# A change to a kernel

A Trainium2 kernel in Tile. Each change is traced through the code before it is run; then its result is given, and at the end why.

## The inputs

From the reference program:

~~~python
D_MODEL = 1024
BATCH = 1
SEQ = 512
DEPTH = 2
HGRN_WIDTH = D_MODEL // 2
HGRN_HEAD_DIM = 128
HGRN_HEADS = HGRN_WIDTH // HGRN_HEAD_DIM
HGRN_CHUNK = 64
HGRN_PROJ = 4 * HGRN_WIDTH
RWKV_WIDTH = D_MODEL // 2
RWKV_HEAD_DIM = 64
RWKV_HEADS = RWKV_WIDTH // RWKV_HEAD_DIM
RWKV_DECAY_LORA = 64
RWKV_AAA_LORA = 64
RWKV_GATE_LORA = 128
RWKV_LN_EPS = 64e-5
RWKV_PROJ = 3 * RWKV_WIDTH + RWKV_DECAY_LORA + RWKV_AAA_LORA + RWKV_GATE_LORA
AR_PROJ = HGRN_PROJ + RWKV_PROJ
ATTN_HEADS = 8
ATTN_HEAD_DIM = D_MODEL // ATTN_HEADS
MOBA_BLOCK = 256
MOBA_TOPK = 3
MOBA_QCHUNK = 64
ROPE_THETA = 10000.0
D_FF = 4 * D_MODEL
PLE_DIM = 256
N_EVEN = (DEPTH + 1) // 2
N_ODD = DEPTH // 2
NORM_EPS = 1e-6
kernel_name = 'hybrid_hgrn2_rwkv7_moba_trunk'
_drawn_inputs = setup_inputs
def setup_inputs(seed: int = 0) -> dict:
    key = jax.random.key(seed)
    ks = iter(jax.random.split(key, 40))
    def normal(shape, scale):
        return jax.random.normal(next(ks), shape, jnp.float32) * scale
    def gain(shape):
        return 1.0 + normal(shape, 0.05)
    D = D_MODEL
    mix_w = HGRN_WIDTH + RWKV_WIDTH
    return {
        'x': normal((BATCH, SEQ, D), 1.0),
        'p': normal((DEPTH, BATCH, SEQ, PLE_DIM), 1.0),
        'attn_norm': gain((DEPTH, D)),
        'mlp_norm': gain((DEPTH, D)),
        'w_in_ar': normal((N_EVEN, D, AR_PROJ), D ** -0.5),
        'w_out_ar': normal((N_EVEN, mix_w, D), mix_w ** -0.5),
        'hgrn_lb': normal((DEPTH + 1, HGRN_WIDTH), 0.5),
        'hgrn_onorm': gain((N_EVEN, HGRN_WIDTH)),
        'rwkv_mu': jax.random.uniform(next(ks), (N_EVEN, RWKV_PROJ), jnp.float32),
        'rwkv_w0': jax.random.uniform(next(ks), (N_EVEN, RWKV_WIDTH), jnp.float32, -3.0, 1.0),
        'rwkv_w2': normal((N_EVEN, RWKV_DECAY_LORA, RWKV_WIDTH), 0.1 * RWKV_DECAY_LORA ** -0.5),
        'rwkv_a0': normal((N_EVEN, RWKV_WIDTH), 0.5),
        'rwkv_a2': normal((N_EVEN, RWKV_AAA_LORA, RWKV_WIDTH), 0.1 * RWKV_AAA_LORA ** -0.5),
        'rwkv_g2': normal((N_EVEN, RWKV_GATE_LORA, RWKV_WIDTH), RWKV_GATE_LORA ** -0.5),
        'rwkv_kk': 0.85 + normal((N_EVEN, RWKV_WIDTH), 0.05),
        'rwkv_ka': 1.0 + normal((N_EVEN, RWKV_WIDTH), 0.05),
        'rwkv_rk': normal((N_EVEN, RWKV_WIDTH), 0.1),
        'rwkv_ln_w': gain((N_EVEN, RWKV_WIDTH)),
        'rwkv_ln_b': normal((N_EVEN, RWKV_WIDTH), 0.02),
        'w_qkv': normal((N_ODD, D, 3 * D), D ** -0.5),
        'w_o_attn': normal((N_ODD, D, D), D ** -0.5),
        'q_norm': gain((N_ODD, ATTN_HEAD_DIM)),
        'k_norm': gain((N_ODD, ATTN_HEAD_DIM)),
        'w_up': normal((DEPTH, D, D_FF), D ** -0.5),
        'w_down': normal((DEPTH, D_FF, D), D_FF ** -0.5),
        'ple_proj': normal((DEPTH, PLE_DIM, D), PLE_DIM ** -0.5),
        'ple_norm': gain((DEPTH, D)),
        'ple_gate': normal((DEPTH, D, D), D ** -0.5),
    }
def setup_inputs(seed=0):
    import zlib
    import numpy as np
    out = dict(_drawn_inputs(seed))
    spreads = {}
    factors = {'hgrn_lb': 3.842,
     'hgrn_onorm': 2.952,
     'rwkv_w2': 8.0,
     'rwkv_a2': 4.176,
     'rwkv_kk': 8.0,
     'rwkv_ka': 3.068,
     'rwkv_ln_w': 3.198,
     'rwkv_ln_b': 7.805,
     'q_norm': 8.0,
     'k_norm': 8.0,
     'ple_norm': 2.725}
    for name, (base, spread) in spreads.items():
        noise = np.random.default_rng([zlib.crc32(name.encode()), seed]).standard_normal(out[name].shape)
        drawn = base * np.exp(spread * noise) if base else spread * noise
        out[name] = jnp.asarray(drawn.astype(out[name].dtype))
    for name, factor in factors.items():
        out[name] = (out[name] * factor).astype(out[name].dtype)
    return out
~~~

## The kernel

This version passes the check below. Parts that the changes do not touch are left out, as marked.

~~~python
import math
from contextlib import ExitStack
import ml_dtypes
import numpy as np
import concourse.bass as bass
import concourse.tile as tile
from concourse import mybir
from concourse._compat import with_exitstack
F32 = mybir.dt.float32
F32R = mybir.dt.float32r
F16 = mybir.dt.float16
BF16 = mybir.dt.bfloat16
I32 = mybir.dt.int32
U8 = mybir.dt.uint8
AF = mybir.ActivationFunctionType
OP = mybir.AluOpType
AX = mybir.AxisListType
PSUM = bass.MemoryType.PSUM
WU = 1024
EB = 4
WB, WSEQ = (3, 4), "BBA"
HB = 6
FD = (3, 3)
ND = (2, 2)
PD = 1
ORDER = "AFHBCO"
R0, R1 = 1.5, 1.5
OFS = 300
P = 128
S = 512
D = 1024
NJ = S // P
KAPPA = math.exp(-0.5)
EPS = 1e-6
LN_EPS = 64e-5
TINY = 2.0 ** -60
MAGIC = float(0x5F3759DF)
VEC = {}
# ... lines 39 to 44 left out
NVEC = _off
CST = {}
# ... lines 47 to 51 left out
NCST = _off
NKEEP = CST["causal"][0]
def host_constants():
    c = np.zeros((P, NCST), np.float32)
    def put(name, a):
        o, n = CST[name]
        c[:, o:o + n] = a.reshape(P, n)
    i = np.arange(P)
    s, t = i[:, None], i[None, :]
    same = (s // 64) == (t // 64)
# ... lines 62 to 65 left out
    for h in (1, 2, 4, 8, 16, 32, 64):
        lev.append(((s // (2 * h)) == (t // (2 * h))) & ((s // h) % 2 == 0) & ((t // h) % 2 == 1))
    lev += [m.T for m in lev[:6]] + [(s // 4 == t // 4) & (s <= t)]
    lev = np.stack(lev, 1).astype(np.uint8).reshape(P, 14 * P).view(np.int32)
# ... lines 70 to 75 left out
    put("hsel", ((s // 64) == np.arange(2)[None, :]).astype(np.float32))
    half = 64
    inv = np.power(np.float32(10000.0), -np.arange(half, dtype=np.float32) / np.float32(half)).astype(np.float32)
    ang = (np.arange(S, dtype=np.float32)[None, :] * inv[:, None]).astype(np.float32)
    cos, sin = np.cos(ang).astype(np.float32), np.sin(ang).astype(np.float32)
    rope = np.stack([np.concatenate([cos, cos], 0), np.concatenate([sin, -sin], 0)], 1)
    return c, lev, seg, np.ascontiguousarray(rope.astype(np.float32))
N_IN, N_QKV = 30, 24
W_ORDER = ([("in", c) for c in range(N_IN)] + [("ple0", c) for c in range(2)] + [("out", c) for c in range(8)]
# ... lines 85 to 87 left out
NW = len(W_ORDER)
WI = {(nm, h): 4 * g + h for g, nm in enumerate("qfigrkv") for h in range(4)}
WI["l", 0], WI["l", 1] = 28, 29
W_INDEX = {n: i for i, n in enumerate(W_ORDER)}
NG = 8
def mlp_order():
    seq = [("u", 0)]
    for g in range(1, NG):
        seq += [("u", g), ("d", g - 1)]
    return seq + [("d", NG - 1)]
def host_weights(inp):
    def tiles(w):
        k, n = w.shape
        c = WU * P // k
        return w.reshape(k // P, P, n // c, c).transpose(2, 1, 0, 3).reshape(n // c, P, WU)
    out = np.empty((NW, P, WU), np.float32)
    def put(name, blocks):
        for c, b in enumerate(blocks):
            out[W_INDEX[(name, c)]] = b
# ... lines 107 to 115 left out
    for l in range(2):
# ... lines 117 to 121 left out
        for kind, b in mlp_order():
            seq += [up[4 * b + c] if kind == "u" else dn[b][c] for c in range(4)]
        put(f"mlp{l}", seq)
    return out
def host_vectors(inp):
    v = np.zeros((P, NVEC), np.float32)
    def put(name, a):
        o, n = VEC[name]
        v[:, o:o + n] = a.reshape(n, P).T
# ... lines 131 to 140 left out
    put("kn", inp["k_norm"][0])
    lora = np.zeros((P, 3, S), np.float32)
    lora[:64, 0] = inp["rwkv_w2"][0]
    lora[64:, 1] = inp["rwkv_a2"][0]
    lora[:, 2] = inp["rwkv_g2"][0]
    return v, lora
@with_exitstack
def trunk(ctx, tc, wts, xT, pT, vecs, lora, cst, lev, seg, rope, out, upto="all", dbg=None, mode=None):
    nc = tc.nc
    V, A, G, T = nc.vector, nc.scalar, nc.gpsimd, nc.tensor
    const = ctx.enter_context(tc.tile_pool(name="const", bufs=1))
    small = ctx.enter_context(tc.tile_pool(name="small", bufs=4))
    nrm = ctx.enter_context(tc.tile_pool(name="nrm", bufs=1))
    pj = ctx.enter_context(tc.tile_pool(name="pj", bufs=2, space=PSUM))
    pmh = ctx.enter_context(tc.tile_pool(name="pmh", bufs=2, space=PSUM))
    pmr = ctx.enter_context(tc.tile_pool(name="pmr", bufs=4, space=PSUM))
    xp = ctx.enter_context(tc.tile_pool(name="xp", bufs=1))
    x = [xp.tile([P, S], F32, name=f"x{k}") for k in range(8)]
    vec = const.tile([P, NVEC], F32, name="vec")
    cs = const.tile([P, NKEEP], F32, name="cs")
    nc.gpsimd.dma_start(cs, cst[:, :NKEEP])
    def vcol(name, i=0, t=None):
        o, _ = VEC[name]
        return (vec if t is None else t)[:, o + i:o + i + 1]
    def cc(name):
        o, n = CST[name]
        return cs[:, o:o + n]
    ident = cc("ident")
    vech = const.tile([P, NVEC], F32, name="vech")
    ones = const.tile([P, 1], F32, name="ones")
    V.memset(ones, 1.0)
    warm = const.tile([P, 1], F32, name="warm")
    A.activation(warm, ones, AF.Exp)
    id16 = const.tile([P, P], F16, name="id16")
    def dump(name, t):
        if dbg is not None and name in dbg:
            nc.sync.dma_start(dbg[name], t)
    W = {"n": 0}
    def wnext(name, c):
        i = W_INDEX[(name, c)]
        parts = []
        u = WU // 2
        for z in range(2):
            sets = W["sets"]
            rp, sp = sets[W["n"] % len(sets)]
            W["n"] += 1
            raw = rp.tile([P, u], F32, name="wr")
            nc.sync.dma_start(raw, wts[i, :, z * u:z * u + u])
            hi = sp.tile([P, u], F32R, name="whi")
            lo = sp.tile([P, u], F32R, name="wlo")
            A.copy(hi, raw)
            V.tensor_sub(lo, raw, hi.bitcast(F32))
            parts.append((hi, lo))
        return parts
    RING = {None: "pj", pj: "pj", pmr: "pmr", pmh: "pmh"}
    def mm3(ps, wh, wl, xh, xl, first, last):
        T.matmul(ps, wh, xh, start=first, stop=False)
        T.matmul(ps, wh, xl, start=False, stop=False)
        T.matmul(ps, wl, xh, start=False, stop=last)
    def gemm(w, acts, evac, nk=8, ring=None, cols=slice(0, S)):
        width = WU // nk
        ntile = width // P
        per = nk // len(w)
        for m in range(ntile):
            ps = (ring or pj).tile([P, S], F32, name=RING[ring])
            for k in range(nk):
                hi, lo = w[k // per]
                o = (k % per) * width + m * P
                mm3(ps[:, cols], hi[:, o:o + P], lo[:, o:o + P], acts[k][0][:, cols], acts[k][1][:, cols],
                    k == 0, k == nk - 1)
            evac(m, ps)
    def rsqrt(m, n, tag):
        y = small.tile([P, n], F32, name=f"rs_{tag}")
        a = small.tile([P, n], F32, name=f"ra_{tag}")
        V.tensor_scalar(a.bitcast(I32), m.bitcast(I32), 1, None, op0=OP.logical_shift_right)
        V.tensor_scalar(y.bitcast(I32), a.bitcast(I32), -1.0, MAGIC, op0=OP.mult, op1=OP.add)
        for _ in range(3):
            V.tensor_mul(a, y, y)
            V.scalar_tensor_tensor(a, a, -0.5, m, op0=OP.mult, op1=OP.mult)
            V.scalar_tensor_tensor(y, a, 1.5, y, op0=OP.add, op1=OP.mult)
        return y
    def split(pool, src, tag, scale=None):
        kw = {"bufs": 4} if tag == "os" else {}
        h = pool.tile([P, S], F32R, name=tag, **kw)
        l = pool.tile([P, S], F32R, name=tag, **kw)
        if scale is None:
            A.copy(h, src)
            V.tensor_sub(l, src, h.bitcast(F32))
        else:
            A.activation(h, src, AF.Copy, scale=scale)
            V.scalar_tensor_tensor(l, src, scale, h.bitcast(F32), op0=OP.mult, op1=OP.subtract)
        return h, l
    class Stats:
        def __init__(self, pool, tag, cols=1):
            self.n, self.cols, self.i = 1, cols, 0
            self.ps = pool.tile([P, 512], F32, name=tag)
        def add(self, sq, rhs):
            for j in range(NJ):
                T.matmul(self.ps[:, j * self.cols:(j + 1) * self.cols], sq[:, j * P:(j + 1) * P], rhs,
                         start=(self.i == 0 and j == 0), stop=(self.i == self.n - 1),
                         skip_group_check=True)
            self.i += 1
        def rs(self, scale, eps, tag, floor=None):
            c = NJ * self.cols
            m = small.tile([P, c], F32, name=f"m_{tag}")
            if floor is None:
                V.tensor_scalar(m, self.ps[:, :c], scale, eps, op0=OP.mult, op1=OP.add)
            else:
                V.tensor_scalar(m, self.ps[:, :c], floor, None, op0=OP.max)
            return rsqrt(m, c, tag)
    class NormAcc:
        def __init__(self, ring):
            self.ring, self.t = ring, None
        def add(self, src, eng="act"):
            sq = nrm.tile([P, S], F32, name="acc") if self.t is None else self.ring()
            if eng == "act":
                A.activation(sq, src, AF.Square)
            else:
                V.tensor_mul(sq, src, src)
            if self.t is None:
                self.t = sq
            else:
                G.tensor_add(self.t, self.t, sq)
        def rs(self, tag):
            st = Stats(pmh, "pmh")
            st.add(self.t, ones)
            return st.rs(1.0 / D, EPS, tag)
    def bcast_rows(rt, cols, pool, tag):
        ps = pool.tile([P, S], F32, name=tag)
        if cols > 1:
            full = nrm.tile([P, S], F32, name="bc")
            V.tensor_copy(full.rearrange("p (c w) -> p c w", w=P // cols),
                          rt[:, :, None].to_broadcast([P, NJ * cols, P // cols]))
        for j in range(NJ):
            lhs = full[:, j * P:(j + 1) * P] if cols > 1 else rt[:, j:j + 1].to_broadcast([P, P])
            T.transpose(ps[:, j * P:(j + 1) * P], lhs, ident)
        return ps
    def norm_finish(st, tag):
        return norm_rows(st.rs(tag))
    def norm_rows(rt):
        ps = bcast_rows(rt, 1, pmh, "pmh")
        rb = nrm.tile([P, S], F32, name="rb")
        A.copy(rb, ps)
        return rt, rb
    def weave(main, side, ratio):
        acc = 0.0
        for _ in main:
            yield
            acc += ratio
            while acc >= 1:
                acc -= 1
                if next(side, 0) is None:
                    yield
        for _ in side:
            yield
    def chain(*gens):
        for g_ in gens:
            yield from g_
    def layer0_mixer(actp):
        ph = ExitStack()
        mp = ph.enter_context(tc.tile_pool(name="mp", bufs=1))
        ex = ph.enter_context(tc.tile_pool(name="ex", bufs=2))
        def E(name="e", bufs=EB, shape=None, dt=F32):
            return ex.tile(shape or [P, S], dt, name=name, bufs=bufs)
        def Hh():
            return ex.tile([P, S], F32, name="h", bufs=HB)
        nc.sync.dma_start(vec, vecs)
        for k in range(2):
            nc.sync.dma_start(x[k], xT[:, k, :])
        first = wnext("in", WI["l", 0])
        for k in range(2, 8):
            nc.sync.dma_start(x[k], xT[:, k, :])
        xs = []
        st = NormAcc(E)
        for k in range(8):
            xs.append(split(actp, x[k], "act", vcol("an0", k)))
            st.add(x[k], "act" if k % 2 else "dve")
        rt, rb = norm_finish(st, "n")
        m32 = mp.tile([P, 14 * P // 4], I32, name="m32")
        sg32 = mp.tile([P, S], I32, name="sg32")
        nc.gpsimd.dma_start(sg32, seg)
        nc.gpsimd.dma_start(m32, lev)
        m8 = m32.bitcast(U8).rearrange("p (l t) -> p l t", t=P)
        sg2 = sg32.bitcast(BF16)
        s64, s128 = sg2[:, :S], sg2[:, S:]
        V.tensor_scalar(vech, vec, 0.5, None, op0=OP.mult)
        o, n = VEC["mu"]
        mu1 = mp.tile([P, n], F32, name="mu1")
        V.tensor_scalar(mu1, vec[:, o:o + n], -1.0, 1.0, op0=OP.mult, op1=OP.add)
        o, n = VEC["ka"]
        kah = mp.tile([P, n], F32, name="kah")
# ... lines 332 to 334 left out
        def mixed(mi, ps, name):
            u = E("u", 1)
            V.tensor_mul(u, ps, rb)
            r = E(name, 1) if name != "e" else E()
            A.activation(r, u, AF.Copy, scale=mu1[:, mi:mi + 1])
            V.scalar_tensor_tensor(r[:, 1:], u[:, :S - 1], vcol("mu", mi), r[:, 1:], op0=OP.mult, op1=OP.add)
            return r
        lwa = mp.tile([P, S], F32, name="lwa")
        sg = mp.tile([P, S], F32, name="sg")
        def lora_evac(i, ps):
            r = mixed(12 + i, ps, "e")
            if i == 0:
                A.activation(lwa[:64], r[:64], AF.Tanh)
                V.tensor_copy(lwa[64:], r[64:])
            else:
                th = E()
                A.activation(th, r, AF.Tanh, scale=0.5)
                G.tensor_scalar(sg, th, 0.5, 0.5, op0=OP.mult, op1=OP.add)
        BH = mp.tile([P, 2, 4, P], F32, name="BH")
        NAs = [mp.tile([P, 2, 2, 2, P], F32, name=f"NA{i}") for i in range(2)]
        KAs = mp.tile([P, 2, 2, 2, P], F32, name="KA")
        BZ = [mp.tile([P, 2, 2, 2, P], F32, name=f"BZ{i}") for i in range(2)]
        GB = mp.tile([P, 4, P], F32, name="GB")
        SB = mp.tile([P, 9, P], F32, name="SB")
        PP = mp.tile([P, 4, P], F16, name="PP")
        for t in (BH, KAs, *NAs, *BZ, GB, SB, PP):
            G.memset(t, 0.0)
        hs = [slice(0, 64), slice(64, 128)]
        def c8(t):
            return t.rearrange("p (c t) -> p c t", t=64)
        def j4(t):
            return t.rearrange("p (j t) -> p j t", t=P)
        def four(lhs, rhs):
            ps = pmr.tile([P, S], F32, name="pmr")
            for i in range(4):
                T.matmul(ps[:, i * P:i * P + P], lhs(i), rhs(i), start=True, stop=True)
            return ps.rearrange("p (i t) -> p i t", i=4)
        o_b = {}
        pre_, un = {}, {}
        def pre(hp, r, k, v):
            lw = E("lw", 2, [P, 3, P])
            nc.gpsimd.dma_start(lw, lora[:, :, hp * P:hp * P + P])
            ps = pmr.tile([P, S], F32, name="pmr")
            T.matmul(ps, lw[:, 0, :], lwa, start=True, stop=True)
            th = E()
            A.activation(th, ps, AF.Tanh, bias=vcol("w0", hp, vech), scale=0.5)
            G.tensor_scalar(th, th, 0.5, 0.5, op0=OP.mult, op1=OP.add)
            yield
            kk = E()
            A.activation(kk, k, AF.Copy, scale=vcol("kk", hp))
            sq = E()
            A.activation(sq, kk, AF.Square)
            yield
            st = Stats(pmr, "pmr", 2)
            st.add(sq, cc("hsel"))
            rk = st.rs(None, None, "kk", floor=1e-24)
            yield
            ps = pmr.tile([P, S], F32, name="pmr")
            T.matmul(ps, lw[:, 1, :], lwa, start=True, stop=True)
            bh = E("bh", 1)
            A.activation(bh, ps, AF.Tanh, bias=vcol("a0", hp, vech), scale=0.5)
            yield
            kh = E("kh", 1)
            G.tensor_scalar(kh, bh, vcol("ka", hp, vech), kah[:, hp:hp + 1], op0=OP.mult, op1=OP.add)
            G.tensor_mul(kh, kh, k)
            pi = E()
            V.tensor_tensor_scan(pi, s64, th, 0.0, op0=OP.mult, op1=OP.add)
            pd = E("pd", 1, [P, 8, 65])
            G.memset(pd[:, :, 0:1], 1.0)
            A.activation(pd[:, :, 1:], c8(pi), AF.Exp, scale=-KAPPA)
            A.activation(pi, pi, AF.Exp, scale=KAPPA)
            dl = small.tile([P, 8], F32, name="dl", bufs=2)
            G.tensor_copy(dl, pd[:, :, 64])
            yield
            ps = bcast_rows(rk, 2, pmr, "pmr")
            V.tensor_mul(kk, kk, ps)
            yield
            bo = E("bo", 2)
            V.scalar_tensor_tensor(bo, r, vcol("rk", hp), kh, op0=OP.mult, op1=OP.mult)
            ar = E("ar", 2, [P, 2, S])
            al, rh_ = ar[:, 0, :], ar[:, 1, :]
            G.tensor_tensor(c8(rh_), c8(r), pd[:, :, 1:65], op=OP.mult)
            yield
            G.tensor_tensor(c8(al), c8(kk), pd[:, :, 0:64], op=OP.mult)
            V.tensor_scalar(bh, bh, -0.5, -0.5, op0=OP.mult, op1=OP.add)
            V.tensor_mul(bh, bh, kk)
            V.tensor_mul(bh, bh, pi)
            yield
            ps = pmr.tile([P, S], F32, name="pmr")
            T.matmul(ps, cc("bones"), bo, start=True, stop=True)
            V.tensor_mul(bo, v, ps)
            V.tensor_mul(kh, kh, pi)
            pre_[hp] = (lw, bh, kh, ar, rh_, bo, dl, v, E("y", 2))
            yield
        pk = [(a, h) for a in range(2) for h in range(2)]
        def p1(hp, g):
            lw, bh, kh, ar, rh_, bo, dl, v, y = pre_[hp]
            gs = slice(g * 256, g * 256 + 256)
            NA, KA, TOK = NAs[g], KAs, []
            un[hp, g] = (NA, TOK)
            for n, (src, dst) in enumerate(((bh, NA), (kh, KA))):
                for h in range(2):
                    A.copy(BH[hs[h], n, :, hs[h]], src[hs[h], gs].rearrange("p (c t) -> p c t", t=64))
                ps = pmr.tile([P, S], F32, name="pmr")
                for c_ in range(4):
                    o = g * 256 + c_ * 64
                    T.matmul(ps[:, c_ * P:c_ * P + P].rearrange("p (x t) -> p x t", x=2), BH[:, n, c_, :],
                             ar[:, :, o:o + 64], start=True, stop=True)
                pv = ps.rearrange("p (a c x t) -> p a c x t", a=2, c=2, x=2)
                for h in range(2):
                    for c_ in range(2):
                        V.tensor_tensor(dst[hs[c_], :, h, :, hs[c_]], pv[hs[h], :, c_, :, :],
                                        tri[hs[h], None, :, :].to_broadcast([64, 2, 2, 64]), op=OP.mult)
                yield
            for a in range(2):
                j = 2 * g + a
                js = slice(j * P, j * P + P)
                ps = pmr.tile([P, S], F32, name="pmr")
# ... lines 453 to 455 left out
                pv = ps.rearrange("p (x f) -> p x f", x=4)
                A.copy(t[:, 0:2, :], pv[:, 0:2, :])
                for c_ in range(2):
                    A.copy(BZ[g][hs[c_], a, :, c_, :], pv[hs[c_], 2:4, :])
                TOK.append(t)
                yield
            ps = pmr.tile([P, S], F32, name="pmr")
            for i, (a, h) in enumerate(pk):
                T.matmul(ps[:, i * 64:i * 64 + 64], KA[:, a, h, 0, :], TOK[a][:, 1, hs[h]], start=True, stop=True)
            for a in range(2):
                A.copy(TOK[a][:, 2, :], ps[:, a * P:a * P + P])
            yield
            ps = pmr.tile([P, S], F32, name="pmr")
            for i, (a, h) in enumerate(pk):
                T.matmul(ps[hs[h], a * P:a * P + P], TOK[a][:, 1, hs[h]], KA[:, a, h, 1, :], start=True, stop=True)
            A.copy(y[:, gs], ps[:, :256])
            yield
        def p2(hp, g):
            NA, TOK = un[hp, g]
# ... lines 475 to 477 left out
            X = E("X", 1, [P, 4, P], F16)
            XT = E("XT", 1, [P, 4, P], F16)
# ... lines 480 to 483 left out
            for l in range(1, 6):
                H = 1 << l
                def lo(t):
                    return t.rearrange("p i (n u) -> p i n u", u=2 * H)[:, :, :, :H]
                def hi(t):
                    return t.rearrange("p i (n u) -> p i n u", u=2 * H)[:, :, :, H:]
                def mask(i, half):
                    m = half(m8[:, i:i + 1, :])
                    return m.to_broadcast([P, 4, 64 // H, H])
                def half4(lhs, rhs):
                    ps = pmr.tile([P, S], F32, name="pmr")
                    pv = ps[:, :256].rearrange("p (i n u) -> p i n u", i=4, u=H)
                    for i in range(4):
                        T.matmul(pv[:, i], lhs[:, i, :], rhs[:, i], start=True, stop=True)
                    return pv
# ... lines 499 to 505 left out
            ps = pmr.tile([P, S], F32, name="pmr")
# ... lines 507 to 512 left out
            ps = pmr.tile([P, S], F32, name="pmr")
# ... lines 514 to 518 left out
            ps = pmr.tile([P, S], F32, name="pmr")
# ... lines 520 to 522 left out
            MU = E("MU", 2, [P, 2, 2, P])
# ... lines 524 to 527 left out
        def p3(hp, g):
            lw, bh, kh, ar, rh_, bo, dl, v, y = pre_[hp]
            NA, TOK, MU = un.pop((hp, g))
            gs = slice(g * 256, g * 256 + 256)
            HS = E("HS", 1, [P, 4, 64])
            for a in range(2):
                bz = BZ[g][:, a]
                ps = pmr.tile([P, S], F32, name="pmr")
# ... lines 536 to 549 left out
            def inner():
                ps = pmr.tile([P, S], F32, name="pmr")
                for i, (a, h) in enumerate(pk):
                    T.matmul(ps[hs[h], a * P:a * P + P], MU[:, a, 0, hs[h]], NA[:, a, h, 1, :], start=True, stop=True)
                V.tensor_add(rh_[:, gs], rh_[:, gs], ps[:, :256])
                yield
                ps = pmr.tile([P, S], F32, name="pmr")
                for i, (a, h) in enumerate(pk):
                    T.matmul(ps[hs[h], a * P:a * P + P], MU[:, a, 1, hs[h]], NA[:, a, h, 1, :], start=True, stop=True)
                V.tensor_add(y[:, gs], y[:, gs], ps[:, :256])
                yield
            def states():
                for c_ in range(4 * g, 4 * g + 4):
# ... lines 563 to 568 left out
                    ps = pmr.tile([P, S], F32, name="pmr")
# ... lines 570 to 575 left out
            ps = pmr.tile([P, S], F32, name="pmr")
# ... lines 577 to 583 left out
        def tail(hp):
            lw, bh, kh, ar, rh_, bo, dl, v, y = pre_.pop(hp)
            dump(f"y{hp}", y)
            ps = pmr.tile([P, S], F32, name="pmr")
# ... lines 588 to 603 left out
            ps = pmr.tile([P, S], F32, name="pmr")
# ... lines 605 to 609 left out
        def run(*gens):
            with tc.high_priority(offset=OFS):
                for g_ in gens:
                    for _ in g_:
                        pass
        KS = [mp.tile([P, S], F32, name=f"KS{i}") for i in range(2)]
# ... lines 616 to 618 left out
        def hgrn(h, q, ff, iv, gproj):
            vt = E("vt", 1, [P, NJ, P])
            ps = pmh.tile([P, S], F32, name="pmh")
# ... lines 622 to 636 left out
            def w4(t):
                return t.rearrange("p (n t) -> p n t", t=4)
# ... lines 639 to 644 left out
            ps = pmh.tile([P, S], F32, name="pmh")
# ... lines 646 to 649 left out
            for l in range(2, 7):
                H = 1 << l
# ... lines 652 to 654 left out
                def w(t):
                    return t.rearrange("p (n t) -> p n t", t=2 * H)
# ... lines 657 to 662 left out
                ps = pmh.tile([P, S], F32, name="pmh")
                for j in range(NJ):
                    js = slice(j * P, j * P + P)
                    T.matmul(ps[:, j * 64:j * 64 + 64], ks[:, js], qs[:, j * 64:j * 64 + 64], start=True, stop=True)
                def hi(t):
                    return t.rearrange("p i (n u) -> p i n u", u=2 * H)[:, :, :, H:]
                V.copy_predicated(hi(at), hi(m8[:, l:l + 1, :]).to_broadcast([P, NJ, 64 // H, H]),
# ... lines 670 to 675 left out
            eb = small.tile([P, NJ], F32, name="eb")
            V.tensor_copy(eb, b[:, P - 1::P])
            V.tensor_mul(q, b, q)
            ps = pmh.tile([P, S], F32, name="pmh")
# ... lines 680 to 683 left out
            ps = pmh.tile([P, S], F32, name="pmh")
# ... lines 685 to 691 left out
            ps = pmh.tile([P, S], F32, name="pmh")
# ... lines 693 to 705 left out
            V.scalar_tensor_tensor(o, o, vcol("on", h), ps, op0=OP.mult, op1=OP.mult)
# ... lines 707 to 713 left out
        acc, xg = NormAcc(E), []
        def proj(c, evac, w=None, ring=None):
            gemm(w or wnext("in", c), xs, lambda m, ps: evac(ps), ring=ring)
        for i in range(2):
            proj(WI["l", i], lambda ps: lora_evac(i, ps), None if i else first, pmr)
        t = {}
        def proj_rkv(h):
            for n, nm in enumerate("rkv"):
                def evac(ps):
                    t[nm, h] = mixed(4 * n + h, ps, nm)
                with tc.high_priority(offset=OFS):
                    proj(WI[nm, h], evac, ring=pmr if h == 0 and nm != "v" else None)
        def proj_h(nm, h):
            def evac(ps):
                u = Hh()
                if nm == "i":
                    V.tensor_mul(u, ps, rb)
                else:
                    V.scalar_tensor_tensor(u, ps, 0.5, rb, op0=OP.mult, op1=OP.mult)
                if nm == "f":
                    A.activation(u, u, AF.Tanh)
                t[nm, h] = u
            proj(WI[nm, h], evac)
            return t[nm, h]
        def out_piece(h):
            for c in range(2):
                def evac(m, ps):
                    k = 4 * c + m
                    V.tensor_add(x[k], x[k], ps)
                    if h == 3:
                        post(k, acc, actp, "act", vcol("mn0", k), xg)
                gemm(wnext("out", 2 * h + c), [o_a[h], o_b[h]], evac, nk=2)
        def pre_h(h):
            return pre(h, t["r", h], t["k", h], t["v", h])
# ... lines 748 to 750 left out
        mx = mp.tile([P, 4], F32, name="lbm")
        V.tensor_max(mx, e[0], e[1])
        V.tensor_max(mx, mx, e[2])
        ee = mp.tile([P, 3, 4], F32, name="lbe")
        for i in range(3):
            V.tensor_sub(ee[:, i, :], e[i], mx)
        A.activation(ee, ee, AF.Exp)
        den = mp.tile([P, 4], F32, name="lbd")
        V.tensor_add(den, ee[:, 0, :], ee[:, 1, :])
        V.tensor_add(den, den, ee[:, 2, :])
        V.reciprocal(den, den)
        lb = mp.tile([P, 4], F32, name="lb")
        V.tensor_mul(lb, ee[:, 0, :], den)
        c1 = mp.tile([P, 4], F32, name="c1")
        V.tensor_scalar(c1, lb, 0.5, 0.5, op0=OP.mult, op1=OP.add)
        c2 = mp.tile([P, 4], F32, name="c2")
        V.tensor_scalar(c2, lb, -0.5, 0.5, op0=OP.mult, op1=OP.add)
        run(pre_h(0), p1(0, 0))
        def step(c, h):
            if c == "A":
                side = [p3(h - 1, 1)] if h else []
                side.append(p1(h, 1))
                if h:
                    side.append(tail(h - 1))
                run(weave(p2(h, 0), chain(*side), R0))
            elif c == "B":
                if h < 3:
                    proj_rkv(h + 1)
            elif c == "C":
                if h < 3:
                    run(weave(p2(h, 1), weave(pre_h(h + 1), p3(h, 0), 1), R1))
                    run(p1(h + 1, 0))
                else:
                    run(weave(p2(h, 1), p3(h, 0), R1))
                    run(p3(3, 1), tail(3))
            elif c == "F":
                for nm in "fqi":
                    proj_h(nm, h)
            elif c == "H":
                hgrn(h, t["q", h], t["f", h], t["i", h], lambda: proj_h("g", h))
            elif c == "O" and h:
                out_piece(h - 1)
        for h in range(4):
            for c in ORDER:
                step(c, h)
        out_piece(3)
        ph.close()
        return acc, xg
    later = []
    def flush():
        for e in later[:]:
            e[0] -= 1
            if e[0] < 0:
                later.remove(e)
                e[1]()
    def later_norm(st, n):
        nf = []
        rt = []
        later.append([0, lambda: rt.append(st.rs("n"))])
        later.append([n, lambda: nf.append(norm_rows(rt[0])[1])])
        return nf
    def ple(l, plp):
        pl = [plp.tile([P, S], F32, name=f"ple{m}") for m in range(8)]
        ps_ = []
        for k in range(2):
            t = tmp.tile([P, S], F32, name="r")
            nc.scalar.dma_start(t, pT[l, :, k, :])
            ps_.append(split(act if l else act2, t, "act" if l else "act2"))
        st = NormAcc(lambda: tmp.tile([P, S], F32, name="xsq"))
        def evac(m, ps):
            A.copy(pl[m], ps)
            st.add(pl[m])
        def body():
            for c in range(2):
                gemm(wnext(f"ple{l}", c), ps_, lambda m, ps: evac(4 * c + m, ps), nk=2, ring=pmh)
            later.append([FD[l], finish])
        def finish():
            rt = st.rs("n")
            V.tensor_scalar(rt, rt, 0.5, None, op0=OP.mult)
            rb = bcast_rows(rt, 1, pmh, "pmh")
            for m in range(8):
                V.scalar_tensor_tensor(pl[m], pl[m], vcol(f"pn{l}", m), rb, op0=OP.mult, op1=OP.mult)
        if l:
            body()
        else:
            later.append([PD, body])
        return pl
    act = ctx.enter_context(tc.tile_pool(name="act", bufs=16))
    def post(m, st, pool, tag, scale, dst):
        dst.append(split(pool, x[m], tag, scale))
        st.add(x[m])
    def wpool(name, raw, split):
        return (ctx.enter_context(tc.tile_pool(name=name + "r", bufs=raw)),
                ctx.enter_context(tc.tile_pool(name=name + "s", bufs=split)))
    wa = wpool("wa", 2, 3)
    W["sets"] = [wa]
    st, xg = layer0_mixer(act)
    if upto == "mix0":
        return
    wb = wpool("wb", WB[0], WB[1])
    W["sets"] = [{"A": wa, "B": wb}[c] for c in WSEQ]
    W["n"] = 0
    act2 = ctx.enter_context(tc.tile_pool(name="act2", bufs=16))
    tmp = ctx.enter_context(tc.tile_pool(name="tmp", bufs=2))
    def proj_out(name, acts, l):
        st, xg = NormAcc(lambda: tmp.tile([P, S], F32, name="xsq")), []
        for c in range(8):
            def evac(m, ps):
                flush()
                V.tensor_add(x[c], x[c], ps)
                post(c, st, act, "act", vcol(f"mn{l}", c), xg)
            gemm(wnext(name, c), acts, evac)
        return st, xg
    def mlp(l, nf, xg):
        hs, pos, xs, wait = {}, 0, [], []
        ph = ExitStack()
        hid = ph.enter_context(tc.tile_pool(name="hid", bufs=20))
        def up(g):
            nonlocal pos
            for c in range(4):
                def evac(m, ps):
                    flush()
                    wait.append((c, ps))
                    while nf and wait:
                        i, q = wait.pop(0)
                        r = tmp.tile([P, S], F32, name="r")
                        V.scalar_tensor_tensor(r, q, 0.0, nf[0], op0=OP.max, op1=OP.mult)
                        A.activation(r, r, AF.Square)
                        hs[g, i] = split(hid, r, "hid")
                gemm(wnext(f"mlp{l}", pos), xg, evac, ring=pmr if pos < 4 else None)
                pos += 1
        def down(g):
            nonlocal pos
            for c in range(4):
                def evac(m, ps):
                    k = 2 * c + m
                    V.tensor_add(x[k], x[k], ps)
                    if g == NG - 1:
                        xs.append(split(act2, x[k], "act2"))
                gemm(wnext(f"mlp{l}", pos), [hs[g, i] for i in range(4)], evac, nk=4)
                pos += 1
        for kind, g in mlp_order():
            (up if kind == "u" else down)(g)
        ph.close()
        return xs
    def gate(l, xs, pl):
        st, xg = (NormAcc(lambda: tmp.tile([P, S], F32, name="xsq")), []) if l == 0 else (None, None)
        for k in range(8):
            def evac(m, ps, c=slice(0, S)):
                t = tmp.tile([P, S], F32, name="r")[:, c]
                A.activation(t, ps[:, c], AF.Tanh, scale=0.5)
                V.scalar_tensor_tensor(t, t, 1.0, pl[k][:, c], op0=OP.add, op1=OP.mult)
                V.tensor_add(x[k][:, c], x[k][:, c], t)
                if l == 0:
                    post(k, st, act, "act", vcol("an1", k), xg)
                else:
                    nc.sync.dma_start(out[:, k, c], x[k][:, c])
            w = wnext(f"gate{l}", k)
            if l == 0 or k < 7:
                gemm(w, xs, evac)
                continue
            for c in (slice(0, S // 2), slice(S // 2, S)):
                gemm(w, xs, lambda m, ps: evac(m, ps, c), cols=c)
        return st, xg
    def attention(st, xg):
        ph = ExitStack()
        ap = ph.enter_context(tc.tile_pool(name="ap", bufs=1))
        ax = ph.enter_context(tc.tile_pool(name="ax", bufs=2))
        tab = {nm: ap.tile([P, 2, S], F32, name=f"t{nm}") for nm in ("qn", "kn")}
        for nm in tab:
            nc.scalar.dma_start(tab[nm], rope)
            V.tensor_scalar(tab[nm], tab[nm], vcol(nm), None, op0=OP.mult)
        cf = ap.tile([P, P], F32, name="cf")
        nc.scalar.dma_start(cf, cst[:, CST["causal"][0]:CST["causal"][0] + P])
        cb = ap.tile([P, P], BF16, name="cb")
        V.tensor_copy(cb, cf)
        idb = ap.tile([P, P], BF16, name="idb")
        V.tensor_copy(idb, ident)
        onesf = ap.tile([P, P], F32, name="onesf")
        V.memset(onesf, 1.0)
        onesr = ap.tile([P, P], F32R, name="onesr")
        V.tensor_copy(onesr, onesf)
        epsc = ap.tile([P, 1], F32, name="epsc")
        V.memset(epsc, EPS)
        LO = G
        res, t = {}, {}
        def rotate(u, nm):
            y = ax.tile([P, S], F32, name="y" + nm)
            b = ax.tile([P, S], F32, name="rb_")
            G.tensor_mul(y, u, tab[nm][:, 0, :])
            V.tensor_mul(b[:64], u[64:], tab[nm][64:, 1, :])
            V.tensor_mul(b[64:], u[:64], tab[nm][:64, 1, :])
            V.tensor_add(y, y, b)
            return y
        def proj(h):
            def gen(n, ev):
                got = []
                gemm(wnext("qkv", 8 + 2 * h + n), xg, lambda m, ps: got.append(ps), ring=pmr if h == 0 else None)
                yield
                yield from ev(got[0])
            def qk(nm):
                def ev(ps):
                    u = ax.tile([P, S], F32, name="u", bufs=3)
                    V.tensor_mul(u, ps, rb)
                    sq = ax.tile([P, S], F32, name="sq", bufs=1)
                    G.tensor_mul(sq, u, u)
                    sh = ax.tile([P, S], F32R, name="sh", bufs=1)
                    sl = ax.tile([P, S], F32R, name="sl", bufs=1)
                    yield
                    A.copy(sh, sq)
                    LO.tensor_sub(sl, sq, sh.bitcast(F32))
                    yield
                    ps = pmh.tile([P, S], F32, name="pmh")
                    T.matmul(ps, onesr, sh, start=True, stop=False)
                    T.matmul(ps, onesr, sl, start=False, stop=True)
                    r = sq
                    A.activation(r, ps, AF.Ln, bias=epsc, scale=1.0 / P)
                    A.activation(r, r, AF.Exp, scale=-0.5)
                    yield
                    V.tensor_mul(u, u, r)
                    yield
                    t[nm, h] = rotate(u, nm)
                    yield
                return ev
            yield from gen(0, qk("kn"))
            yield from gen(1, qk("qn"))
        def head(h):
            q, k = (t.pop((nm, h)) for nm in ("qn", "kn"))
            pts = []
            for i in range(NJ):
                n = (i + 1) * P
                ps = pmr.tile([P, S], F32, name="pmr")
                T.matmul(ps[:, :n], q[:, i * P:n], k[:, :n], start=True, stop=False)
                T.matmul(ps[:, i * P:n], idb, cb, start=False, stop=True)
                mx = small.tile([P, 1], F32, name="mx")
                V.reduce_max(mx, ps[:, :n], axis=AX.X)
                V.tensor_scalar(mx, mx, -P ** -0.5, None, op0=OP.mult)
                pt = ax.tile([P, n], F32, name=f"pt{i}")
                sm = small.tile([P, 1], F32, name="sm")
                A.activation(pt, ps[:, :n], AF.Exp, bias=mx, scale=P ** -0.5, accum_out=sm)
                V.reciprocal(sm, sm)
                SCALE(pt, sm)
                pts.append(pt)
                yield
            pv = []
            for j in range(NJ):
                n = (NJ - j) * P
                ps = pmr.tile([P, S], F32, name="pmr")
                for i in range(j, NJ):
                    T.transpose(ps[:, (i - j) * P:(i - j + 1) * P], pts[i][:, j * P:j * P + P], ident)
                tp = ax.tile([P, n], F32, name=f"pv{j}")
                A.copy(tp, ps[:, :n])
                pv.append(tp)
                yield
            ps = pmr.tile([P, S], F32, name="pmr")
            for j in range(NJ):
                T.matmul(ps[:, j * P:], vt[:, j, h * P:h * P + P], pv[j], start=j == 0, stop=j == NJ - 1)
            res[h] = split(act2, ps, "act2")
            yield
        def SCALE(pt, sm):
            V.tensor_scalar(pt, pt, sm, None, op0=OP.mult)
        vt = ap.tile([P, NJ, D], F32, name="vt")
        def values(g, pools, after=None):
            ps = [p_.tile([P, S], F32, name=RING[p_]) for p_ in pools]
            for i in range(4):
                for z, (wh, wl) in enumerate(wnext("qkv", 4 * g + i)):
                    k = 2 * i + z
                    for j in range(NJ):
                        xh, xl = (c[:, j * P:j * P + P] for c in xg[k])
                        T.matmul(ps[j], xh, wh, start=k == 0, stop=False)
                        T.matmul(ps[j], xh, wl, start=False, stop=False)
                        T.matmul(ps[j], xl, wh, start=False, stop=k == 7)
                if i == 1 and g == 0:
                    t["n"] = norm_finish(st, "n")
            for j in range(NJ):
                A.activation(vt[:, j, g * S:g * S + S], ps[j], AF.Copy, scale=t["n"][0][:, j:j + 1])
        tc.keep_in_program_order(nc.scalar.preload_act_table_set("natural_log_exp_and_others"))
        values(0, [pmr] * 4)
        values(1, [pj, pj, pmh, pmh])
        rb = t["n"][1]
        for _ in proj(0):
            pass
        for h in range(8):
            for _ in weave(proj(h + 1), head(h), 1) if h < 7 else head(h):
                pass
        ph.close()
        return [res[h] for h in range(8)]
    with tc.tile_pool(name="plp", bufs=1) as plp:
        nf = later_norm(st, ND[0])
        pl = ple(0, plp)
        xs = mlp(0, nf, xg)
        st, xg = gate(0, xs, pl)
    o = attention(st, xg)
    with tc.tile_pool(name="plp", bufs=1) as plp:
        pl = ple(1, plp)
        st, xg = proj_out("o", o, 1)
        xs = mlp(1, later_norm(st, ND[1]), xg)
        gate(1, xs, pl)
OUT_SHAPE = (P, 8, S)
def host_arrays(inputs):
    inp = {k: np.asarray(v) for k, v in inputs.items()}
    c, lev, seg, rope = host_constants()
    v, lora = host_vectors(inp)
    return {
        "wts": host_weights(inp),
        "xT": np.ascontiguousarray(inp["x"][0].T.reshape(8, P, S).transpose(1, 0, 2)),
        "pT": np.ascontiguousarray(inp["p"][:, 0].transpose(0, 2, 1).reshape(2, 2, P, S).transpose(0, 2, 1, 3)),
        "vecs": v, "lora": lora, "cst": c, "lev": lev, "seg": seg, "rope": rope,
    }
def kernel(**inputs):
    import concourse.bacc as _bacc
    from concourse.bass_utils import run_bass_kernel_spmd as _run
    nc = _bacc.Bacc("TRN2", target_bir_lowering=False, num_devices=1)
    arrays, args = {}, []
    for name, a in host_arrays(inputs).items():
        arrays[f"in_{name}_dram"] = a
        args.append(nc.dram_tensor(f"in_{name}_dram", a.shape, mybir.dt.from_np(a.dtype), kind="ExternalInput").ap())
    args.append(nc.dram_tensor("out_0_dram", OUT_SHAPE, F32, kind="ExternalOutput").ap())
# ... lines 1069 to 1074 left out
~~~

## The check

Each version is built for the chip and then run in the instruction-level simulator with its race detector on. The run must end, and the outputs must be finite and agree with the reference within bounds. A version can fail by a data race, a semaphore race, a deadlock, NaN or inf, wrong values, a read of memory that it has not written, or a refusal by the build. The simulator fills memory that was never written with NaN and refuses most reads of bytes that still belong to an earlier tile. Tile gives a tile its slot at its first write; tiles of one tag take their slots in the order in which the code first writes them, while other ready work may be reordered; a deadlock over slots is found when the kernel is built.

## Change 1, to the kernel above

~~~diff
--- before.py
+++ after.py
@@ -20,8 +20,9 @@
 EB = 4
 WB, WSEQ = (3, 4), "BBA"
 HB = 6
+RA = 0.7
 FD = (3, 3)
-ND = (2, 2)
+ND = (1, 1)
 PD = 1
 ORDER = "AFHBCO"
 R0, R1 = 1.5, 1.5
@@ -169,6 +170,11 @@
     vech = const.tile([P, NVEC], F32, name="vech")
     ones = const.tile([P, 1], F32, name="ones")
     V.memset(ones, 1.0)
+    epsc = const.tile([P, 2], F32, name="epsc")
+    V.memset(epsc[:, :1], EPS)
+    V.memset(epsc[:, 1:], 4 * EPS)
+    onesr = const.tile([P, P], F32R, name="onesr")
+    V.tensor_copy(onesr, ones.to_broadcast([P, P]))
     warm = const.tile([P, 1], F32, name="warm")
     A.activation(warm, ones, AF.Exp)
     id16 = const.tile([P, P], F16, name="id16")
@@ -261,6 +267,17 @@
                 self.t = sq
             else:
                 G.tensor_add(self.t, self.t, sq)
+        def rows(self, half=0):
+            hi = self.ring()
+            A.copy(hi.bitcast(F32R), self.t)
+            V.tensor_sub(self.t.bitcast(F32R), self.t, hi)
+            ps = pmh.tile([P, S], F32, name="pmh")
+            T.matmul(ps, onesr, hi.bitcast(F32R), start=True, stop=False)
+            T.matmul(ps, onesr, self.t.bitcast(F32R), start=False, stop=True)
+            r = nrm.tile([P, S], F32, name="rb")
+            A.activation(r, ps, AF.Ln, bias=epsc[:, half:half + 1], scale=4.0 ** half / D)
+            A.activation(r, r, AF.Exp, scale=-0.5)
+            return r
         def rs(self, tag):
             st = Stats(pmh, "pmh")
             st.add(self.t, ones)
@@ -276,8 +293,7 @@
             T.transpose(ps[:, j * P:(j + 1) * P], lhs, ident)
         return ps
     def norm_finish(st, tag):
-        return norm_rows(st.rs(tag))
-    def norm_rows(rt):
+        rt = st.rs(tag)
         ps = bcast_rows(rt, 1, pmh, "pmh")
         rb = nrm.tile([P, S], F32, name="rb")
         A.copy(rb, ps)
@@ -796,6 +812,8 @@
         out_piece(3)
         ph.close()
         return acc, xg
+    def LNEXP():
+        tc.keep_in_program_order(nc.scalar.preload_act_table_set("natural_log_exp_and_others"))
     later = []
     def flush():
         for e in later[:]:
@@ -805,9 +823,7 @@
                 e[1]()
     def later_norm(st, n):
         nf = []
-        rt = []
-        later.append([0, lambda: rt.append(st.rs("n"))])
-        later.append([n, lambda: nf.append(norm_rows(rt[0])[1])])
+        later.append([n, lambda: nf.append(st.rows())])
         return nf
     def ple(l, plp):
         pl = [plp.tile([P, S], F32, name=f"ple{m}") for m in range(8)]
@@ -825,9 +841,7 @@
                 gemm(wnext(f"ple{l}", c), ps_, lambda m, ps: evac(4 * c + m, ps), nk=2, ring=pmh)
             later.append([FD[l], finish])
         def finish():
-            rt = st.rs("n")
-            V.tensor_scalar(rt, rt, 0.5, None, op0=OP.mult)
-            rb = bcast_rows(rt, 1, pmh, "pmh")
+            rb = st.rows(1)
             for m in range(8):
                 V.scalar_tensor_tensor(pl[m], pl[m], vcol(f"pn{l}", m), rb, op0=OP.mult, op1=OP.mult)
         if l:
@@ -926,13 +940,6 @@
         V.tensor_copy(cb, cf)
         idb = ap.tile([P, P], BF16, name="idb")
         V.tensor_copy(idb, ident)
-        onesf = ap.tile([P, P], F32, name="onesf")
-        V.memset(onesf, 1.0)
-        onesr = ap.tile([P, P], F32R, name="onesr")
-        V.tensor_copy(onesr, onesf)
-        epsc = ap.tile([P, 1], F32, name="epsc")
-        V.memset(epsc, EPS)
-        LO = G
         res, t = {}, {}
         def rotate(u, nm):
             y = ax.tile([P, S], F32, name="y" + nm)
@@ -953,18 +960,18 @@
                     u = ax.tile([P, S], F32, name="u", bufs=3)
                     V.tensor_mul(u, ps, rb)
                     sq = ax.tile([P, S], F32, name="sq", bufs=1)
-                    G.tensor_mul(sq, u, u)
+                    A.activation(sq, u, AF.Square)
                     sh = ax.tile([P, S], F32R, name="sh", bufs=1)
                     sl = ax.tile([P, S], F32R, name="sl", bufs=1)
                     yield
                     A.copy(sh, sq)
-                    LO.tensor_sub(sl, sq, sh.bitcast(F32))
+                    V.tensor_sub(sl, sq, sh.bitcast(F32))
                     yield
                     ps = pmh.tile([P, S], F32, name="pmh")
                     T.matmul(ps, onesr, sh, start=True, stop=False)
                     T.matmul(ps, onesr, sl, start=False, stop=True)
                     r = sq
-                    A.activation(r, ps, AF.Ln, bias=epsc, scale=1.0 / P)
+                    A.activation(r, ps, AF.Ln, bias=epsc[:, :1], scale=1.0 / P)
                     A.activation(r, r, AF.Exp, scale=-0.5)
                     yield
                     V.tensor_mul(u, u, r)
@@ -1024,18 +1031,20 @@
                     t["n"] = norm_finish(st, "n")
             for j in range(NJ):
                 A.activation(vt[:, j, g * S:g * S + S], ps[j], AF.Copy, scale=t["n"][0][:, j:j + 1])
-        tc.keep_in_program_order(nc.scalar.preload_act_table_set("natural_log_exp_and_others"))
+        LNEXP()
         values(0, [pmr] * 4)
         values(1, [pj, pj, pmh, pmh])
         rb = t["n"][1]
         for _ in proj(0):
             pass
         for h in range(8):
-            for _ in weave(proj(h + 1), head(h), 1) if h < 7 else head(h):
+            for _ in weave(proj(h + 1), head(h), RA) if h < 7 else head(h):
                 pass
         ph.close()
         return [res[h] for h in range(8)]
     with tc.tile_pool(name="plp", bufs=1) as plp:
+        LNEXP()
+        st.ring = lambda: tmp.tile([P, S], F32, name="xsq")
         nf = later_norm(st, ND[0])
         pl = ple(0, plp)
         xs = mlp(0, nf, xg)
~~~

### Trace

1. The diff, hunk by hunk.
   - Constants: `RA = 0.7` is new, and `ND` goes from (2, 2) to (1, 1).
   - Const pool: `epsc` [P, 2] and `onesr` [P, P] F32R are added. The copies in attention's `ap` pool are removed later in the diff.
   - `NormAcc.rows`: takes one tile from `self.ring()`, rewrites `self.t` (tag `acc` of `nrm`, bufs=1), uses one `pmh` bank, and writes one `nrm` tile of tag `rb` (bufs=1).
   - `norm_rows` is folded into `norm_finish`.
   - `LNEXP` wraps the table preload.
   - `later_norm` queues one entry instead of two.
   - `ple.finish` calls `st.rows(1)` in place of `st.rs`, the halving and `bcast_rows`.
   - Attention: the square moves to ScalarE, the subtract moves to VectorE, the bias becomes `epsc[:, :1]`, and the weave ratio becomes RA.
   - Layer 0 call site: `LNEXP()`, and `st.ring` is set to the `xsq` tag of `tmp` (bufs=2).

2. New operands. `epsc` has both columns written by two memsets before any use. `onesr` is written in full by `V.tensor_copy(onesr, ones.to_broadcast([P, P]))`, after `V.memset(ones, 1.0)`. Both sit in `const`, which stays open for the whole kernel, so attention reads the same names from the enclosing scope. The const growth is 512 bytes plus a padded `epsc`. The full SBUF total cannot be formed from the printed lines.

3. The numbers in `rows`. The matmul of an all-ones 128×128 with `self.t` puts the column sum over partitions into every row. `hi` is the F32R rounding of `self.t`, and `self.t` then holds the remainder, so the sum keeps its precision. With half=0 the result is exp(-0.5·ln(sum/D + EPS)), the reciprocal root. With half=1 the scale is 4/D and the bias 4·EPS, so the result is half of that, which replaces the removed multiplication by 0.5. The values agree. The ACT operands are SBUF or PSUM tiles, and the matmul writes one 512-column bank with `start=True` first. The Trainium skill's PSUM page advises exactly that for an accumulation chain like this one: its first matmul clears the bits.

4. Is the ring of the layer-0 accumulator dead when `rows` runs? It was built as `NormAcc(E)`, and `ph.close()` ends the `ex` pool. The line `st.ring = lambda: tmp.tile(...)` replaces it before `later_norm`, and `tmp` is open. This closes.

5. Layer 0 queue. `later` starts as [1, norm], [PD=1, body]. The first `flush` brings both to 0, and the second fires both. The norm takes `xsq` for `hi`, and its matmul ends the use of the mixer's `acc`. Then `body` writes a new `acc` and seven `xsq` tiles. Each `xsq` is freed by its own `G.tensor_add`. These are in order and drain.

6. Does the new `rb` in `finish` collide with `nf[0]`? `finish` is queued with 3 at the second flush and fires at the sixth, inside `up(1)`. `nf[0]` is still read by every later up evacuation, through `up(7)`. Tag `rb` has one slot, so the Ln of `finish` must wait for the last of those reads. Do those reads need anything from `finish`? They need `pmr` or `pj` banks, `tmp` tag `r`, and `hid`. `finish` holds one `pmh` bank, which the MLP does not use, and its `pl` results are read only in `gate`. Other ready work can go ahead, so this is a long stall and not a cycle on the printed lines.

7. Layer 1 queue, the other use of `finish`. `ple(1)` runs `body()` at once. Its first `add` makes `self.t` the `acc` tile, here called acc_p. Seven `xsq` tiles follow and are released by their adds. Then `later.append([FD[l], finish])` puts in [3, finish]. `later` was otherwise empty, since all layer-0 entries fired in the MLP.
   `proj_out` then calls `gemm(wnext(name, c), acts, evac)` for c = 0..7. With nk=8, width = 1024 // 8 = 128, so ntile = 1, and there is one evac and one `flush` per c.
   - c=0: the count becomes 2. `post` makes the first `add`, a new `acc` tile, acc_o. Tag `acc` has one slot, so its first write waits for acc_p to be released.
   - c=1: the count becomes 1. The add takes xsq_1, and ScalarE squares into it. `G.tensor_add(self.t, self.t, sq)` needs acc_o.
   - c=2: the count becomes 0. The add takes xsq_2, and its `G.tensor_add` needs acc_o too.
   - c=3: the count becomes -1, and `finish` fires before this evac's own add. `rows(1)` runs `hi = self.ring()`, the third `xsq` tile.

8. Who frees what at that point? acc_p is released after its last accessor, which is now the second matmul in `rows`, `T.matmul(ps, onesr, self.t.bitcast(F32R), ...)`. That matmul follows `V.tensor_sub(self.t.bitcast(F32R), self.t, hi)`, which needs `A.copy(hi.bitcast(F32R), self.t)`. This copy is the first write of `hi`, so it needs an `xsq` slot. The pool is `tc.tile_pool(name="tmp", bufs=2)`, and the `xsq` call gives no bufs of its own, so there are two slots. They go to xsq_1 and xsq_2, which the code writes first. xsq_1 is freed only after its `G.tensor_add` into acc_o. acc_o needs the `acc` slot, which needs acc_p released.
   The chain is: `hi` waits for xsq_1; xsq_1 waits for acc_o; acc_o waits for acc_p; acc_p waits for `hi`. It closes on itself.

9. Can reordering open the cycle? It could only if `hi` were first written before xsq_1 or xsq_2, but tiles of one tag are first written in code order. Could a seventh ple tile still in use matter? It only drains earlier and gives the two slots that xsq_1 and xsq_2 take. Could acc_o use another slot? `nrm` has bufs=1 and the `acc` call gives no override. Before the change, `finish` used `st.rs`, whose matmuls read acc_p directly and took a `pmh` bank and `small` tiles but no `xsq`. The early acc_o therefore only waited a while. The new ring tile is the added edge.

10. The remaining places. In `later_norm` for layer 1, `rows` would fire at the second MLP flush, after proj_out's seven `xsq` tiles, with no later accumulator ahead of it. In attention, `sq`, `sh` and `sl` are written and read in the same order as before; only the square and the subtract change engine. Both weave generators are exhausted whatever the ratio: the leftover `side` is drained, and `next(side, 0)` tolerates an ended generator. For `proj(h + 1)` as main and `head(h)` as side, a ratio of 0.7 only delays the head, and `t` is keyed by head.

11. Weighing. The arithmetic, initialisation and ring replacement close, and the shared `rb` slot in layer 0 costs time only. The layer-1 cycle through the one `acc` slot and two `xsq` slots holds on every schedule and arises when slots are assigned, before any value is computed. The forecast is a deadlock over slots, found when the kernel is built.

Verdict before the run: it deadlocks (chance of passing: 4 in 100).

### Result

The version deadlocked.

~~~text
DeadlockException: Deadlock detected!
Tile acc_10240 (needed by I-10241, InstActivation from kernel.py::263) is waiting for a slot of tag 'acc' (without tag= or offset=, a tile's tag is its name) of pool 'nrm' (bufs=1); all of that tag's slots are held by acc_10107.
Tile xsq_10369 (needed by I-10370, InstTensorCopy from kernel.py::272) is waiting for a slot of tag 'xsq' (without tag= or offset=, a tile's tag is its name) of pool 'tmp' (bufs=2); all of that tag's slots are held by xsq_10284, xsq_10329.
Tile whi_10980 (needed by I-10982, InstTensorCopy from kernel.py::197) is waiting for a slot of tag 'whi' (without tag= or offset=, a tile's tag is its name) of pool 'wbs' (bufs=4); all of that tag's slots are held by whi_10852, whi_10858, whi_10902, whi_10940.
Tile wr_11058 (needed by I-11059, InstDMACopy from kernel.py::194) is waiting for a slot of tag 'wr' (without tag= or offset=, a tile's tag is its name) of pool 'wbr' (bufs=3); all of that tag's slots are held by wr_10978, wr_10984, wr_11024.
Tile pj_10862 (needed by I-10863, InstMatmult from kernel.py::203) is waiting for a slot of tag 'pj' (without tag= or offset=, a tile's tag is its name) of pool 'pj' (bufs=2); all of that tag's slots are held by pj_10774, pj_10818.
Tile whi_11066 (needed by I-11068, InstTensorCopy from kernel.py::197) is waiting for a slot of tag 'whi' (without tag= or offset=, a tile's tag is its name) of pool 'was' (bufs=3); all of that tag's slots are held by whi_10896, whi_10946, whi_11020.
Tile wr_11192 (needed by I-11193, InstDMACopy from kernel.py::194) is waiting for a slot of tag 'wr' (without tag= or offset=, a tile's tag is its name) of pool 'war' (bufs=2); all of that tag's slots are held by wr_11064, wr_11142.
If the tiles on a line above must be live at the same time, raise bufs= for their tag or give some of them another tag.
  line 1078, in kernel: with tile.TileContext(nc) as tc:
~~~

## Trying a fix

Step 8 found it: xsq_10369 is `hi`, barred by xsq_10284 and xsq_10329; their adds need acc_10240, barred by acc_10107, which `rows` still reads. `hi` needs a slot outside tag `xsq`. Tag `r` of `tmp` has the same shape and no earlier user waiting on this accumulator.

~~~diff
--- before.py
+++ after.py
@@ -269,5 +269,5 @@
                 G.tensor_add(self.t, self.t, sq)
         def rows(self, half=0):
-            hi = self.ring()
+            hi = tmp.tile([P, S], F32, name="r")
             A.copy(hi.bitcast(F32R), self.t)
             V.tensor_sub(self.t.bitcast(F32R), self.t, hi)
~~~

In layer 1 the earlier `r` tiles are only the two `ple` inputs, released by their splits, so `hi` gets a slot, the matmuls release acc_10107 and the adds drain. In layer 0, earlier `r` tiles need the first norm at most. Tag `r` already has this shape, so the tile adds no space. `tmp` is open at every call of `rows`. A space total, a type rule or a numeric bound hidden by the deadlock remains the risk. Chance of passing: 87 in 100.

The patched version was refused by the build.

~~~text
DOES NOT COMPILE: [INTERNAL_ERROR] [NCC_INLA001] Unhandled exception with message: === BIR verification failed ===
Reason: Instruction output is consumed by FP32r matmult I-5036 but is not rounded to FP32r
Instruction: I-4798
Opcode: Activation
Instruction Source: (Activation: I-4798)Source Kernel "kernel:"File "kernel.py",line 263
Output index: 0
Argument AP:
Access Pattern: [[512,128],[1,512]]
Offset: 0
Memory Location: {acc_4797}@SB<0,22592>(128x2048)#Internal DebugInfo: <acc_4797||[128, 512]>
[cut]
~~~

### A second try, on top of the first

The slot deadlock is gone; the first cause was right, and a refusal that it hid now shows. The verifier names acc_4797: the Activation I-4798, line 263, is `A.activation(sq, src, AF.Square)` with F32 output, while FP32r matmul I-5036 consumes that tile. The rest of the message is cut. In `rows`, which change 1 added, `V.tensor_sub(self.t.bitcast(F32R), self.t, hi)` writes the rounded remainder back into the accumulator, and the second matmul reads it there. The later rounded write does not cover the Square's unrounded one; the `G.tensor_add` outputs are plain F32 too. The remainder needs its own tile with only rounded writers. `split(tmp, self.t, "r")` supplies both halves as F32R tiles, the form the other matmul operands already use, and leaves the accumulator F32 throughout.

~~~diff
--- before.py
+++ after.py
@@ -269,10 +269,8 @@
                 G.tensor_add(self.t, self.t, sq)
         def rows(self, half=0):
-            hi = tmp.tile([P, S], F32, name="r")
-            A.copy(hi.bitcast(F32R), self.t)
-            V.tensor_sub(self.t.bitcast(F32R), self.t, hi)
+            hi, lo = split(tmp, self.t, "r")
             ps = pmh.tile([P, S], F32, name="pmh")
-            T.matmul(ps, onesr, hi.bitcast(F32R), start=True, stop=False)
-            T.matmul(ps, onesr, self.t.bitcast(F32R), start=False, stop=True)
+            T.matmul(ps, onesr, hi, start=True, stop=False)
+            T.matmul(ps, onesr, lo, start=False, stop=True)
             r = nrm.tile([P, S], F32, name="rb")
             A.activation(r, ps, AF.Ln, bias=epsc[:, half:half + 1], scale=4.0 ** half / D)
~~~

No tile read by an FP32r matmul in `rows` keeps an unrounded writer. The pair takes both slots of tag `r`; earlier `r` tiles drain into splits, and the pair is released by two matmuls that need only a `pmh` bank, so no cycle forms in either layer. The accumulator is now released at the subtract. No tile size grows. A numeric bound, or another refusal behind the cut message, is what remains; both seem unlikely. Chance of passing: 90 in 100.

The patched version passed the check.

The run confirms that no slot cycle or rounding refusal remains and that the values hold; the patched version was not run on a chip. The patch cures both faults and keeps `rows`, at the price of both `r` slots during it. `st.ring = ...` is now idle and could go. Try 1's "only the two `ple` inputs" holds for the tiles written in layer 1 alone: `mlp(0)` and `gate(0)` wrote `r` tiles earlier. Try 2's "earlier `r` tiles drain into splits" is not true of all of them: those of `gate(0)` drain into a `V.tensor_add`, and the pair of an earlier `rows` drains into its matmuls. None of these waits for the pair. No hunk was tested alone.

## Why change 1 failed

Two rules decide the case. By the settings of the check, tiles of one tag get their slots in code order of first write, so a scratch tile inside a deferred finish must not need a slot held by tiles that wait for what the finish releases.

The second rule comes from the build's verifier, as its message states it: an instruction output consumed by an FP32r matmul must be rounded to FP32r. It named the `Square` that starts the accumulator, although `V.tensor_sub(self.t.bitcast(F32R), self.t, hi)` rewrote the same tile later. An in-place rounding therefore does not satisfy it. Before the change the accumulator went as plain F32 into the matmuls of `Stats.add`, against the F32 `ones`, and in the printed lines the FP32r operands came from `split`, `wnext` or attention's `sh`, `sl` and `onesr`, tiles with rounded writers.

On a chip. The build stops while the instructions are being ordered, so no program exists and nothing reaches a chip.

The trace in hindsight. The forecast was right. Steps 7 and 8 decided it: counting `[3, finish]` down over c=0 to c=3, then chaining `hi`, xsq_1, acc_o and acc_p. Step 6's reading of the shared `rb` slot fits the runs, as the message names no `rb` tile and the patched version still has that wait. The trace missed a second fault: step 3 followed the remainder into `self.t` and judged its precision, but did not ask which instructions had written that tile before an FP32r matmul read it. The deadlock hid this until the first try. The values of the `rows` arithmetic, which step 3 found to agree, held in the patched version's run.

To carry over. When a deferred finish gains a scratch tile from a ring, count which tiles of that tag are first written before it fires, and check whether they need a slot which that finish itself must release. When an FP32r matmul reads a tile, directly or through a bitcast, check every writer of that tile, not the last one alone.
